# A change to a kernel

A Trainium2 kernel in raw Bass. Each change is traced through the code before it is run; then its result is given, and at the end why.

## The inputs

From the reference program:

~~~python
D_MODEL = 1024
BATCH = 1
SEQ = 512
DEPTH = 1
GRID_W = 64
PLE_DIM = 256
ATT_HEADS = 8
ATT_KV_HEADS = 2
HEAD_DIM = 128
Q_BLOCK = 128
ROPE_THETA = 10000.0
DN_HEADS = 8
DN_DK = 128
DN_DV = 128
CONV_K = 5
CHUNK = 64
EPS = 1e-6
ATT_W = ATT_HEADS * HEAD_DIM
KV_W = ATT_KV_HEADS * HEAD_DIM
DN_KW = DN_HEADS * DN_DK
DN_VW = DN_HEADS * DN_DV
IN_SIZES = (ATT_W, KV_W, KV_W, ATT_W,
            DN_KW, DN_KW, DN_VW, 2 * DN_HEADS, 2 * DN_HEADS, DN_VW,
            D_MODEL, D_MODEL)
IN_W = ATT_W + 2 * KV_W + ATT_W + 2 * DN_KW + DN_VW + 4 * DN_HEADS + DN_VW + 2 * D_MODEL
DEPTH_2 = 2
N_MIXERS = 2
SB_HEADS = 16
SB_HEAD_DIM = D_MODEL // SB_HEADS
DIFF_HEADS = 8
DIFF_HEAD_DIM = D_MODEL // (2 * DIFF_HEADS)
DIFF_V_DIM = 2 * DIFF_HEAD_DIM
ROPE_THETA_2 = 500000.0
ROT_DIM = DIFF_HEAD_DIM // 4
D_FF = -(-8 * D_MODEL // (3 * 256)) * 256
NEG_INF = -1e30
N_SB = (DEPTH_2 + 1) // 2
N_DIFF = DEPTH_2 // 2
_drawn_inputs = setup_inputs
def setup_inputs(seed=0):
    out = dict(first_inputs(seed))
    for name, value in second_inputs(seed + 1).items():
        if name != "x":
            out[name + "_2"] = value
    return out
def setup_inputs(seed=0):
    import zlib
    import numpy as np
    out = dict(_drawn_inputs(seed))
    spreads = {}
    factors = {'q_norm': 8.0,
     'k_norm': 8.0,
     'dn_norm': 3.491,
     'norm_post': 3.733,
     'ple_norm': 4.334,
     'attn_norm_2': 4.256,
     'q_norm_2': 8.0,
     'k_norm_2': 8.0,
     'lambda_q1_2': 4.366,
     'lambda_k1_2': 3.401,
     'lambda_q2_2': 3.251,
     'lambda_k2_2': 8.0,
     'sub_norm_2': 146.119,
     'ffn_norm_2': 4.393}
    for name, (base, spread) in spreads.items():
        noise = np.random.default_rng([zlib.crc32(name.encode()), seed]).standard_normal(out[name].shape)
        drawn = base * np.exp(spread * noise) if base else spread * noise
        out[name] = __import__('jax').numpy.asarray(drawn.astype(out[name].dtype))
    for name, factor in factors.items():
        out[name] = (out[name] * factor).astype(out[name].dtype)
    return out
~~~

## The kernel

This version passes the check below. Parts that the changes do not touch are left out, as marked.

~~~python
import math
from contextlib import ExitStack
import numpy as np
import concourse.bass as bass
from concourse import mybir
F32 = mybir.dt.float32
F32R = mybir.dt.float32r
I32 = mybir.dt.int32
ALU = mybir.AluOpType
ACT = mybir.ActivationFunctionType
AX_X = mybir.AxisListType.X
S = 512
# ... lines 13 to 25 left out
CONST_NAMES = ["ones", "ident", "blk64", "rot_b", "tri_u", "tri_l", "neg_tri_l", "neg_ones",
# ... lines 27 to 36 left out
PE_B, DV_B, AC_B, PO_B = 0.86, 0.69, 0.62, 1.25
# ... lines 38 to 49 left out
        self.kind, self.key, self.n = kind, key, n
# ... lines 51 to 53 left out
class Slots:
    def __init__(self, n):
        self.held, self.before, self.i = [False] * n, [None] * n, -1
    def ready(self):
        return not all(self.held)
    def take(self):
        n = len(self.held)
        i = next(j % n for j in range(self.i + 1, self.i + 1 + n) if not self.held[j % n])
        self.i, self.held[i] = i, True
        return i, self.before[i]
    def give(self, i, by):
        self.held[i], self.before[i] = False, by
# ... lines 66 to 69 left out
    def ready(self, n=1):
        return sum(not h and self.order.due(t) for h, t in zip(self.held, self.free_at)) >= n
    def take(self):
        i = min((i for i, h in enumerate(self.held) if not h), key=lambda i: self.free_at[i])
        self.held[i] = True
        b = self.ids[i]
        self.order.uses[b] += 1
        self.order.fills[b] += self.told
        u = Use(b, self.order.uses[b], self.order.fills[b])
        u.slot, u.t, u.home = i, self.free_at[i], self
        return u
    def give(self, u):
        self.held[u.slot] = False
        self.free_at[u.slot] = self.order.bank_free[u.b] = self.order.now
class Operand:
    def __init__(self, sem, hi, lo):
        self.sem, self.hi, self.lo = sem, hi, lo
        self.ready, self.seen, self.t = {}, set(), {}
class Order:
    def __init__(self):
        self.steps, self.at, self.count = [], {}, {}
        self.clock = {"PE": 0.0, "DV": 0.0, "AC": 0.0, "PO": 0.0, "DMA": 0.0}
# ... lines 92 to 94 left out
        self.now, self.margin, self.block = 0.0, MARGIN, 0
        self.pair_done, self.n_pair_marks, self.pair_t = {}, 0, {}
    def behind(self, *steps):
        self.now = max([self.now] + [s.t for s in steps if s])
    def due(self, t):
        return self.forced or t <= self.clock["PE"] - self.margin
    def add(self, kind, *key, cost=(), after=0.0, u=None):
        n = self.count[kind] = self.count.get(kind, 0) + 1
        st = Step(kind, key, n)
        self.steps.append(st)
        self.at[(kind,) + key] = st
        t = max(self.now, after)
        if u:
            st.u, t = u, max(t, u.t)
        if cost and cost[0][0] == "PE" and self.aside != (kind not in ("mul", "tok")):
            self.aside = not self.aside
            self.clock["PE"] += CHANGE
        for q, c in cost:
            t = self.clock[q] = max(self.clock[q], t + (HOP if cost[0][0] != "PE" or t > self.now else 0.0)) + c
            if q == "PE" and kind[:3] == "lv_":
                t += TAIL_32
        self.now = st.t = t
        return st
    def main(self, kind, *key, cost=(), after=0.0, u=None):
        self.now = self.clock["PE"]
        return self.add(kind, *key, cost=cost, after=after, u=u)
    def spawn(self, lane, gen):
        self.lanes.setdefault(lane, [[], 0.0, False, ""])[0].append(gen)
    def advance(self, lane):
        n = len(self.steps)
        self.now = max(lane[1], 0.0)
# ... lines 126 to 131 left out
        lane[1] = self.now
        return not lane[2]
    def step(self, force=False):
        moved = False
        names = sorted(self.lanes, key=lambda n: PRIORITY.get(n[:4], 3))
# ... lines 137 to 146 left out
    def runs(self, lane):
        return lane[0] and lane[1] <= self.clock["PE"] - self.margin and self.dry(lane, SLACK)
    def dry(self, lane, slack):
        return all(self.clock[q] <= self.clock["PE"] + slack for q in lane[3].split())
    def begins(self, lane):
        return max([lane[1]] + [self.clock[q] for q in lane[3].split() if q != "PE"])
    def drain(self, *names):
        n = 0
        while any(self.lanes[k][0] for k in (names or list(self.lanes)) if k in self.lanes):
# ... lines 156 to 172 left out
def arrange(o, n_pairs):
    main = Banks(o, [0, 1])
    def split(p, parts=range(4), half=None):
        if p >= n_pairs:
            return
        for a in parts:
            if half != 1:
                st = o.main("w_hi", p, a, cost=[("AC", AC_B)])
                st.after = o.pair_done.get(p - 2)
            if half != 0:
                o.pair_t[p] = o.main("w_lo", p, a, cost=[("DV", DV_B)], after=o.at["w_hi", p, a].t).t
                if a == 3 and p + 2 < n_pairs:
                    o.main("load", p + 2)
    def block(u, op, k, first, last, fine=True):
# ... lines 187 to 196 left out
        t = max(op.t.get(k, 0.0), u.t if first else 0.0, o.pair_t[p] if b == 0 else 0.0)
# ... lines 198 to 209 left out
    def gemm(op, K, done):
# ... lines 211 to 217 left out
        done(u)
        o.step()
    def gemm2(op, dones, banks=main):
        o.until(lambda: banks.ready(2))
        us = [banks.take() for _ in dones]
        o.clock["PE"] = max([o.clock["PE"]] + [u.t for u in us])
# ... lines 224 to 227 left out
        for u, done in zip(us, dones):
            done(u)
        o.step()
    def gemm_tok(op, done):
# ... lines 232 to 234 left out
        for tb in range(4):
# ... lines 236 to 239 left out
            o.clock["PE"] = max(o.clock["PE"], u.t, o.pair_t[p])
# ... lines 241 to 247 left out
            done(tb, u)
# ... lines 249 to 251 left out
    def low(op, k, kind, *key, then=None):
        t_hi = o.now
        def run():
            st = o.main(kind, *key, cost=[("DV", DV_B)], after=t_hi)
# ... lines 256 to 265 left out
        st = o.add(kind, *key, cost=cost, u=u)
# ... lines 267 to 270 left out
    raw_h, k_uses = Operand("u_lo", "u_h", "u_l"), []
    for a in range(4):
        o.clock["AC"] = max(o.clock["AC"], 6.0 + 2.1 * a)
        split(0, [a])
        for k in (2 * a, 2 * a + 1):
            st = o.main("u_x", k, cost=[("AC", AC_B), ("DV", DV_B)])
            raw_h.ready[k], raw_h.t[k] = ("u_lo", st.n), st.t
# ... lines 278 to 299 stand in the diff
        banked("ar_ss", key, cost=[("PE", PE_B), ("AC", AC_B), ("AC", AC_B)])
        o.behind(turned)
        yield "DV"
        o.add("ar_rot", key, cost=[("DV", DV_B), ("PO", PO_B)])
        yield "DV"
        iq, q_old = None, None
        if key[0] == "q":
            while not q_slots.ready():
                yield "DV"
            iq, q_old = q_slots.take()
# ... lines 310 to 322 stand in the diff
    us = [kbanks.take(), kbanks.take()]
    for k in range(KT):
        for u in us:
            block(u, raw_h, k, k == 0, k == KT - 1)
        if 2 <= k <= 5:
            o.main("norm_sq", k + 2, cost=[("AC", AC_B), ("DV", DV_B)])
    for u, key in zip(us, ("k0", "k1")):
# ... lines 330 to 334 left out
    o.pair_t[p] = o.at["w_lo", p, 0].t
    for tb in range(4):
        u = vbanks.take()
        o.clock["PE"] = max(o.clock["PE"], o.pair_t[p])
        for j in range(4):
            if (tb, j) == (2, 3):
                u_col = ring.take()
                o.main("h_col", cost=[("PE", 0.4)], u=u_col)
                ring.give(u_col)
            if (tb, j) == (1, 0):
                un = ring.take()
                t = o.main("norm", cost=[("PE", 0.9), ("AC", 1.3)], u=un).t
                ring.give(un)
                o.clock["DV"] = max(o.clock["DV"], t)
            st = o.main("tok", p, tb, j, cost=[("PE", 0.72)])
            st.u, st.op, st.p, st.tb, st.q, st.need = u, raw_h, p, tb, j, None
        u.t = o.clock["PE"]
        v_uses.append(u)
    t_pe, o.clock["PE"] = o.clock["PE"], t
    o.pair_done[p] = ("bank", u)
    o.block += 16
    for k in range(KT + 1):
        if k < KT:
            o.main("h_x", k, cost=[("DV", DV_B), ("AC", AC_B)])
        if k == 2:
            o.main("h_cp", cost=[("AC", 0.3)])
        if k in (4, 5, 6, 7):
            st = o.main("av_out", k - 4, cost=[("AC", 0.4)], after=v_uses[k - 4].t)
# ... lines 363 to 368 stand in the diff
        if k in (2, 4, 6, 8):
            split(p + 1, [k // 2 - 1], 1)
        if k:
# ... lines 372 to 381 stand in the diff
    u = ring.take()
# ... lines 383 to 389 stand in the diff
        u = scan_bank.take()
        o.add("gate_tr", cost=[("PE", 0.4)], u=u)
        scan_bank.give(u)
        yield "AC DV"
# ... lines 394 to 402 left out
        o.add("g_row", cost=[("DMA", 2.0)])
        t_row = o.now
        for d in range(2):
            o.now = t_row
            o.add("g_ld", 0, d, cost=[("DMA", 3.0)])
    o.spawn("decay", decay_lane())
    ua_slots, dz_slots = Slots(2), Slots(2)
    keep, work, acc, pads = Slots(2), Slots(1), Slots(2), Slots(4)
    kept, scan_last, ua_outs = {}, {}, [0, 0]
    taps, sigs = {"cv_kq": 0, "cv_v": 0}, {"cv_kq": 0, "cv_v": 0}
    def att_lane(hd):
        while ("ar_out", f"q{hd}") not in o.at:
            yield
        o.behind(o.at["ar_out", f"q{hd}"])
        iq, uo = o.at["ar_out", f"q{hd}"].iq, None
        for qb in range(5):
# ... lines 419 to 422 left out
            if qb > 1:
# ... lines 424 to 426 left out
                o.behind(o.at["at_t", hd, qb - 2])
                o.add("at_o", hd, qb - 2, cost=[("PE", 0.9)], u=uo)
            t = max(o.now, o.at["at_n", hd, qb - 1].t) if qb else o.now
            if qb:
                banked("at_t", hd, qb - 1, cost=[("PE", 0.45), ("AC", AC_B)])
                o.now = t
            if qb < 4:
                banked("at_s", hd, qb, cost=[("PE", PE_B), ("DV", DV_B), ("AC", AC_B)]).iq = iq
                yield "DV"
                o.add("at_n", hd, qb, cost=[("DV", 0.15), ("DV", 0.5)])
        o.behind(o.at["at_t", hd, 3])
# ... lines 438 to 440 left out
        q_slots.give(iq, o.at["at_s", hd, 3])
        while ("az_out", hd) not in o.at:
            yield "DV"
        o.behind(o.at["az_out", hd])
        st = o.add("at_m", hd, cost=[("DV", DV_B)])
        st.u, st.i = uo, o.at["az_out", hd].i
        ua_outs[st.i] += 1
        st.out_n = ua_outs[st.i]
        obank_att.give(uo)
        ua_slots.give(st.i, st)
    def silu_lane(kind, hd, u, i, old):
# ... lines 452 to 456 left out
        st = o.add(kind + "_out", hd, cost=[("DV", DV_B)])
        st.u, st.i = u, i
        main.give(u)
    def z_done(kind, hd, slots):
        def done(u):
            u.t = o.clock["PE"]
            i, old = slots.take()
            o.spawn("silu", silu_lane(kind, hd, u, i, old))
        return done
    def conv_done(i):
        def done(u):
# ... lines 468 to 471 left out
            o.spawn("con2" if i >= 16 else "conv", conv_lane(i, ip, st.t))
        return done
    def conv_lane(i, ip, t_in):
# ... lines 475 to 479 left out
        o.behind(a_old)
        lane = "cv_v" if what == "v" else "cv_kq"
        for j in range(5):
            st = o.add("cv_t", i, j, cost=[("DV", 0.8) if j else ("AC", AC_B)], after=t_in)
# ... lines 484 to 491 left out
        st = o.add("cv_act", i, cost=[("DV", DV_B)])
        st.ia, st.ip, st.lane, st.lane_n = ia, ip, lane, sigs[lane]
# ... lines 494 to 504 left out
        if what == "k":
# ... lines 506 to 508 left out
            o.behind(kept[hd][1])
        st = o.add("cv_sq", i, cost=[("AC", AC_B)])
        st.ia, st.ip = ia, ip
# ... lines 512 to 516 left out
        if what == "q" and hd:
            o.behind(o.at["pr_kk", hd - 1])
        st = banked("cv_r", i, cost=[("PE", PE_B), ("AC", AC_B), ("AC", AC_B)])
        st.ip = ip
        yield "DV"
        st = o.add("cv_n", i, cost=[("DV", DV_B)])
        st.ia, st.ip, st.hd, st.what = ia, ip, hd, what
        st.keep = kept[hd] if what == "k" else None
# ... lines 525 to 532 left out
    def prep_lane(hd):
# ... lines 534 to 539 left out
        o.behind(w_old, o.at["cv_n", hd], o.at["cv_n", 8 + hd])
        def add(kind, *key, cost, ring_=True, hold=False):
            st = banked(kind, *key, cost=cost, hold=hold) if ring_ else o.add(kind, *key, cost=cost)
            st.hd, st.keep, st.k_old, st.w_old = hd, ikeep, k_old, w_old
            return st
        for d in range(2):
            while ("g_ld", hd, d) not in o.at:
                yield
            o.behind(o.at["g_ld", hd, d])
            yield "DV"
            add("pr_g", hd, d, cost=[("AC", AC_B), ("DV", 4 * DV_S)], ring_=False)
            if hd < 7:
                t = o.now
                o.add("g_ld", hd + 1, d, cost=[("DMA", 4.0)])
                o.now = t
# ... lines 555 to 559 left out
        st = add("pr_kk", hd, cost=[("PE", 1.7), ("DV", 2 * DV_B), ("DV", 8 * DV_S), ("AC", 1.2)], hold=True)
        st.u2 = ring.take()
# ... lines 562 to 582 left out
        st = add("lv_p2", hd, cost=[("PE", 0.3), ("DV", 1.2)], hold=True)
        st.u2 = ring.take()
# ... lines 585 to 593 left out
        st = add("lv_q2", hd, cost=[("PE", 0.25), ("DV", 0.5)])
# ... lines 595 to 601 left out
        def add(kind, s, cost, banked_=True):
            st = banked(kind, hd, s, cost=cost, bank=scan_bank) if banked_ else o.add(kind, hd, s, cost=cost)
            st.hd, st.s, st.keep, st.ou = hd, s, ikeep, ou
            return st
# ... lines 606 to 632 left out
        st = o.add("on_a", hd, cost=[("AC", AC_B), ("AC", AC_B)])
        st.u = ou
# ... lines 635 to 639 left out
        st = banked("on_b", hd, cost=[("PE", PE_B), ("AC", AC_B), ("AC", AC_B), ("DV", DV_B), ("DV", DV_B)])
# ... lines 641 to 646 left out
        _, old = early.take()
# ... lines 648 to 655 left out
    def early_done(m):
        def done(u):
# ... lines 658 to 697 left out
        for which in ("ya", "yd"):
# ... lines 699 to 718 left out
        o.now = max(o.now, ld.t + 1.5)
        yield "AC"
        st = o.add("re_hi", which, k, cost=[("AC", AC_B)])
        st.i, st.ld = ld.i, ld
        yield "DV"
        st = o.add("re_lo", which, k, cost=[("DV", DV_B)])
        st.i = ld.i
        op = ya if which == "ya" else yd
        op.ready[k], op.t[k] = ("re_lo", st.n), st.t
# ... lines 728 to 748 left out
    def gate_done(which, m):
        def done(u):
# ... lines 751 to 755 left out
    for which in ("att", "dn"):
# ... lines 757 to 759 left out
    def ya_done(m):
        def done(u):
# ... lines 762 to 765 left out
    def yd_done(m):
        def done(u):
# ... lines 768 to 789 left out
        st = o.main("sq", name, k, cost=[("AC", AC_B)])
        st.src, st.k, st.name, st.first, st.i, st.adder = src, k, name, n == 0, n % 2, None
        st.old, st.last = s["free"][n % 2], s["add"] or ("sq", st.n)
# ... lines 793 to 801 left out
        st = o.main("rstd", name, cost=[("PE", PE_B), ("AC", AC_B), ("AC", AC_B)])
        st.u, st.name, st.last, st.tail = banks.take(), name, sums[name]["add"], sums[name]["tail"]
        banks.give(st.u)
        return st
    def y_done(m):
        def done(u):
# ... lines 808 to 816 left out
    def e_done(m):
        def done(u):
# ... lines 819 to 822 left out
    h.ready, h.seen = {}, set()
# ... lines 824 to 841 left out
    def z_done(m):
        def done(u):
# ... lines 844 to 861 left out
    h.ready, h.seen = {}, set()
    def feed(name, k):
        st = o.main("fd", name, k, cost=[("AC", AC_B)])
        st.k, st.name = k, name
# ... lines 866 to 892 left out
    def vproj(layer, j):
# ... lines 894 to 898 left out
        def done(tb, u):
# ... lines 900 to 904 left out
        while not all(key in o.at for key in ready):
# ... lines 906 to 910 left out
        st = o.add("os_lo", name, k, cost=[("DV", DV_B)])
        op.ready[k], op.t[k] = ("os_lo", st.n), st.t
    def out_proj(op, name):
# ... lines 914 to 919 left out
        def done(m):
# ... lines 921 to 933 left out
    def ffn(layer):
# ... lines 935 to 938 left out
        def g_done(k, half):
            def done(u):
# ... lines 941 to 948 left out
        def u_done(k, half):
            def done(u):
# ... lines 951 to 958 left out
        for half in range(2):
# ... lines 960 to 964 left out
            def d_done(m, half=half):
                def done(u):
# ... lines 967 to 980 left out
    qk, su, sp, wt = Slots(3), [Slots(1), Slots(1)], Slots(3), Slots(2)
# ... lines 982 to 984 left out
        while m not in qk_of:
# ... lines 986 to 1004 left out
        while m not in qk_of:
# ... lines 1006 to 1036 left out
        st = o.add("st_out", m, cost=[("DV", 0.6)])
        st.u = uo
# ... lines 1039 to 1046 left out
        iqk, old = qk.take()
# ... lines 1048 to 1086 left out
    qk, rope_tmp = Slots(3), Slots(2)
# ... lines 1088 to 1091 left out
    def rope2_lane(which, m, u, iqk, old):
        while not rope_tmp.ready():
            yield "DV"
        i, t_old = rope_tmp.take()
        o.behind(t_old)
        st = o.add("br_in", which, m, cost=[("DV", DV_B), ("AC", AC_B)], after=u.t)
        st.u, st.which, st.old, st.i = u, which, t_old, i
# ... lines 1099 to 1102 left out
        banked("br_rot", which, m, cost=[("PE", PE_B), ("DV", DV_B)]).i = i
# ... lines 1104 to 1108 left out
        st = o.add("br_out", which, m, cost=[("DV", DV_B), ("DV", DV_B)])
        st.which, st.iqk, st.old, st.i = which, iqk, old, i
        rope_tmp.give(i, st)
    def score_lane(m):
# ... lines 1113 to 1118 left out
        for qb in range(4):
# ... lines 1120 to 1123 left out
            o.now = 0.0
            o.behind(o.at["br_out", "q", m], o.at["br_out", "k", m], p_old)
# ... lines 1126 to 1129 left out
            o.spawn(f"dft{m % 2}", mix_lane(m, qb, ip, iat, at_old, iqk))
            yield "DV"
    def mix_lane(m, qb, ip, iat, at_old, iqk):
        f = (qb + 1) / 4
        o.behind(o.at["df_s", m, qb])
        yield "DV"
        st = o.add("df_p", m, qb, cost=[("DV", 0.15), ("DV", 0.15), ("DV", 0.15 + 0.3 * f), ("DV", 0.15 + 0.54 * f)])
        st.ip = ip
# ... lines 1138 to 1141 left out
        st = banked("df_t", m, qb, cost=[("PE", 0.11 * (qb + 1)), (engine, 0.2 + 0.5 * f)])
        st.ip, st.iat, st.old = ip, iat, at_old
# ... lines 1144 to 1151 left out
        o.behind(on_old)
        yield "AC PE"
        st = banked("df_o", m, cost=[("PE", 2.2), ("AC", AC_B), ("AC", AC_B)], bank=obk)
        st.iat, st.old = iat, on_old
# ... lines 1156 to 1161 left out
        st = o.add("df_out", m, cost=[("DV", DV_B)])
        on_slot.give(0, st)
    ob = Operand("os_lo", "ob_h", "ob_l")
    for m in range(KT):
        o.spawn("score", score_lane(m))
        behind = [("df_out", m)] + [("br_out", "k", 7)] * (m > 3) + [("v_out", 1, 3, 3)] * (m == 7)
        o.spawn("split", split_lane("ob", ob, m, behind))
    for m in range(KT):
        o.until(qk.ready)
        iqk, old = qk.take()
        qk_of[m] = iqk
        for which in "qk":
            def done(u, which=which, m=m, iqk=iqk, old=old):
                u.t = o.clock["PE"]
                if not m and which == "q":
                    rstd("attn1", ring)
                o.spawn("rop" + which, rope2_lane(which, m, u, iqk, old))
            gemm(h, KT, done)
# ... lines 1180 to 1183 left out
def build(nc, wstream, wba, consts, vecs, cossin, pos, xT, pT, outT):
# ... lines 1185 to 1187 left out
    steps, at = order.steps, order.at
    ctx = ExitStack()
    with ctx:
# ... lines 1191 to 1193 left out
        def sem(name):
            if name not in named:
                named[name] = ctx.enter_context(nc.semaphore(name))
            return named[name]
        filled = [sem(f"filled{b}") for b in range(8)]
# ... lines 1199 to 1205 left out
        with nc.sbuf_tensor("arena", [128, NA, S], F32) as arena:
            pass
        arena_r = sb("arena_r", [128, NA, S], F32R)
        with nc.sbuf_tensor("pad", [128, 2, S], F32) as pad:
            pass
        pad_r = sb("pad_r", [128, 2, S], F32R)
        with nc.sbuf_tensor("GS", [128, 2, S], F32) as GS:
            pass
        GS_r = sb("GS_r", [128, 2, S], F32R)
        with nc.sbuf_tensor("on_t", [128, 2, S], F32) as on_t:
            pass
        on_r = sb("on_r", [128, 2, S], F32R)
        with nc.sbuf_tensor("rv", [128, 2, 2, 128], F32) as rv:
            pass
        rv_r = sb("rv_r", [128, S], F32R)
        st = sb("st", [128, 2, 2, 128])
# ... lines 1222 to 1228 left out
        psum = [ps[:, i, :] for i in range(8)]
# ... lines 1230 to 1233 left out
        def A(i, n=None):
            return arena[:, i, :] if n is None else arena[:, i:i + n, :]
        def R(i):
            return arena_r[:, i, :]
        C = {n: cst[:, i, :] for i, n in enumerate(CONST_NAMES)}
# ... lines 1239 to 1263 left out
        wb = A(38, 2).rearrange("p a b -> p (a b)")
# ... lines 1265 to 1272 left out
        sq_acc, sq_tmp, h_rs, h_tmp, k_in = A(22), (A(23), A(24), A(20), A(26)), A(25), (A(20), A(26)), (A(23), A(24))
        HI["yd_l"] = [R(17)] + [R(35 + k) for k in range(6)] + [R(8)]
        HI["oa_h"] = [pad_r[:, 0, :], pad_r[:, 1, :], on_r[:, 0, :], on_r[:, 1, :]] + [R(34 + k) for k in range(4)]
        HI["ob_h"] = [GS_r[:, 0, :], GS_r[:, 1, :], rv_r[:, :]] + [R(i) for i in (39, 20, 21, 22)] + [HI["hh"][7]]
# ... lines 1277 to 1282 stand in the diff
                   for i in range(2)]
        B_of, G_of, TM = [A(18), A(19)], [A(20), on_t[:, 1, :]], A(21)
        TA, M64 = n64(TM[:, 0:256]), n64(TM[:, 256:512])
        (hB, hM), (hC0, hC1), (hT, hX) = ((n32(A(i)[:, 0:256]), n32(A(i)[:, 256:512])) for i in (22, 23, 24))
        hC, q_tile, acc_of, dz_of = (hC0, hC1), A(25), [A(38), X[1]], [A(26), A(40)]
        pad_of, on_o, on_e = [pad[:, 0, :], pad[:, 1, :], X[2], X[4]], A(39), on_t[:, 0, :]
        er_of = [on_t[:, 0, :], on_t[:, 1, :]]
        gate_of = {"att": [X[k] for k in (7, 4, 2, 1, 6, 5, 3, 0)], "dn": [A(27 + k) for k in range(KT)]}
        stage_of = {"ya": [A(26), A(35), A(36)], "yd": [A(26), on_t[:, 0, :], on_t[:, 1, :]]}
        pin, y_, e_ = A(18, 2), [A(9 + i) for i in range(8)], [A(i) for i in range(8)]
        z_of = [A(38), A(39)]
        SQ = {"y": (A(35), [A(36), A(37)], A(40)), "z": (A(35), [A(36), A(37)], A(40)),
              "attn0": (None, [A(35), A(36), A(37)], A(40)), "ffn0": (A(26), [A(27), A(28)], A(29)),
              "attn1": (A(39), [A(27), A(28)], A(40)), "ffn1": (A(26), [A(27), A(28)], A(29))}
        v8, o8 = wide(0, 8), [A(8 + i) for i in range(8)]
        qk_of = [(A(16), A(17)), (A(18), A(19)), (A(38), A(39))]
        sp_of, wt_of, su_of = ([A(i, 2) for i in ids] for ids in ((20, 22, 24), (26, 28), (30, 32)))
        cos2, sin2, cosk = A(37), A(38), st[:, :, :, :].rearrange("p a b n -> p (a b n)")
        rot_of = {"q": C["lev01"], "k": C["lev23"]}
        qk2_of = [(A(16), A(17)), (A(18), A(19)), (A(23), A(24))]
        br_tmp = [(A(20), A(21), A(22)), (pad[:, 0, :], pad[:, 1, :], on_t[:, 0, :])]
        pp_of, at_of = [A(25, 2), A(27, 2)], [A(29, 4), A(33, 4)]
        f_sl, f_pr = [A(22), A(23)], [A(24), A(25)]
# ... lines 1306 to 1312 left out
        X01 = [A(9 * i + 3, 2).rearrange("p d (c n) -> p d c n", c=4) for i in range(2)]
        B01 = A(18, 2).rearrange("p d (c n) -> p d c n", c=4)
# ... lines 1315 to 1318 left out
        def level_mask(s):
            a = 64 * (s % 2)
            m = C[("lev01", "lev23", "lev4i")[s // 2]][:, a:a + 64].rearrange("p (d n) -> p d n", d=2)
# ... lines 1322 to 1329 left out
        def ar_in_done(name):
            if name[0] == "k":
                return sem("ar_in"), int(name[1]) + 1
            u = at["ar_in", name].u
# ... lines 1334 to 1340 left out
        class Waits:
            def __init__(self, engine):
                self.engine, self.seen = engine, {}
            def wait_ge(self, s, n):
                if self.seen.get(id(s), 0) < n:
                    self.seen[id(s)] = n
                    self.engine.wait_ge(s, n)
        def sync(sp):
# ... lines 1349 to 1358 left out
            sp.dma_start(A(36, 2), cossin).then_inc(sem("ld_rest"), 16)
            for q in steps:
                if q.kind == "load":
                    p = q.key[0]
                    sp.wait_ge(sem("w_lo"), 4 * (p - 1))
                    sp.dma_start(raw[:, p % 2, :], wstream[p]).then_inc(sem(f"ld_w{p % 2}"), 16)
                elif q.kind == "at_m":
                    hd = q.key[0]
                    sp.wait_ge(drained[q.u.b], q.u.n)
# ... lines 1368 to 1376 stand in the diff
                    sp.dma_start(spill3[:, m, :], X[7]).then_inc(sem("eg_out"), 16)
                elif q.kind == "eg_ld":
                    m = q.key[0]
                    if m == 0:
# ... lines 1381 to 1423 left out
                elif q.kind == "trig_load":
                    u = at["xo", "ffn0", 1, 7].u
                    sp.wait_ge(drained[u.b], u.n)
                    sp.dma_start(A(32).bitcast(I32), pos).then_inc(sem("ld_pos"), 16)
# ... lines 1428 to 1433 left out
        def tensor(pe):
            w = Waits(pe)
            def mm(out, lhsT, rhs, start, stop):
                return pe.matmul(out, lhsT, rhs, start=start, stop=stop, skip_group_check=True)
            def tr(out, in_):
                return pe.transpose(out, in_, C["ident"])
            w.wait_ge(sem("ld_vec"), 32)
            for q in steps:
                kind = q.kind
                if kind == "mul":
# ... lines 1444 to 1446 left out
                    if q.p in (0, 2) and q.j == 0:
                        w.wait_ge(sem("w_lo"), 4 * q.p + q.b // 4 + 1)
                    elif q.b == 0 and q.j == 0:
                        w.wait_ge(sem("w_lo"), 4 * (q.p + 1))
# ... lines 1451 to 1464 left out
                elif kind == "tok":
# ... lines 1466 to 1468 left out
                    if q.q == 0 and q.tb == 0:
                        w.wait_ge(sem("w_lo"), 4 * (q.p + 1))
# ... lines 1471 to 1483 left out
                elif kind == "norm":
                    w.wait_ge(sem("norm_add"), 7)
                    mm(psum[q.u.b][:, :], C["ones"], sq_acc, True, True).then_inc(filled[q.u.b], 1)
                elif kind == "h_col":
                    w.wait_ge(sem("norm_rs"), 1)
                    for tb in range(4):
                        i = mm(psum[q.u.b][:, tb:tb + 1], h_rs[:, tb * 128:tb * 128 + 128], C["ident"][:, 0:1], tb == 0,
                               tb == 3)
                    i.then_inc(filled[q.u.b], 1)
                elif kind == "ar_ss":
                    u = q.u
# ... lines 1495 to 1501 stand in the diff
                        w.wait_ge(drained[q.u.b], q.u.n - 1)
                    o = psum[q.u.b][0:32, :]
                    for k in range(KT):
# ... lines 1505 to 1509 left out
                elif kind == "gate_tr":
                    t = at["gate_mm",].u
# ... lines 1512 to 1514 left out
                    rows = A(40)[0:32, :]
                    for tb in range(4):
                        i = pe.transpose(psum[q.u.b][:, tb * 32:tb * 32 + 32], rows[:, tb * 128:tb * 128 + 128],
                                         C["ident"][0:32, 0:32])
                    i.then_inc(filled[q.u.b], 1)
                elif kind == "gate_cum":
# ... lines 1521 to 1523 left out
                    for tb in range(4):
                        mm(cum[:, tb, 0:8], C["tri_u"], g3(graw)[:, tb, 0:8], tb == 0, False)
                        mm(cum[:, tb, 8:16], C["tri_l"], g3(graw)[:, tb, 8:16], False, False)
                    mm(b[:, 128:192], C["ones"], graw, False, True).then_inc(filled[q.u.b], 1)
# ... lines 1528 to 1551 left out
                elif kind == "at_o":
# ... lines 1553 to 1557 left out
                    if q.n == 1:
                        for j in range(4):
                            t = at["av_out", j].u
# ... lines 1561 to 1566 left out
                elif kind == "cv_r":
# ... lines 1568 to 1571 left out
                    mm(psum[u.b][:, :], C["ones"], pad_of[q.ip], True, True).then_inc(filled[u.b], 1)
# ... lines 1573 to 1721 left out
                elif kind == "on_b":
# ... lines 1723 to 1727 left out
                    mm(psum[u.b][:, :], C["ones"], on_e, True, True).then_inc(filled[u.b], 1)
                elif kind == "rstd" and q.last:
                    u, (acc, tmp, _) = q.u, SQ[q.name]
# ... lines 1731 to 1733 left out
                    i = mm(psum[u.b][:, :], C["ones"], acc, True, not q.tail)
                    if q.tail:
                        w.wait_ge(sem("sq"), q.tail.n)
                        i = mm(psum[u.b][:, :], C["ones"], tmp[q.tail.i], False, True)
                    i.then_inc(filled[u.b], 1)
                elif kind == "sq_mm":
# ... lines 1740 to 1743 left out
                    i = mm(psum[u.b][:, :], C["ones"], SQ["attn0"][1][q.i], k == 0, k == 7)
                    i.then_inc(filled[u.b] if k == 7 else sem("sq_mm"), 1)
                elif kind == "rs_col":
                    u, rs = q.u, SQ[f"attn{q.key[0]}"][2]
# ... lines 1748 to 1750 left out
                    for tb in range(4):
                        i = mm(psum[u.b][:, tb:tb + 1], rs[:, tb * 128:tb * 128 + 128], C["ident"][:, 0:1], tb == 0,
# ... lines 1753 to 1769 left out
                elif kind == "st_w":
# ... lines 1771 to 1777 left out
                    for b in range(2):
                        i = mm(psum[u.b + b][:, 0:n], C["neg_tri_l"], sp[:, b, 0:n], False, kb == 3)
                    if kb < 3:
                        w.wait_ge(sem("st_sum"), at["st_su", m, kb + 1].n)
                        for b in range(2):
                            i = mm(psum[u.b + b][:, 128:n], C["neg_ones"], su_of[m % 2][:, b, kb * 128 + 128:S], False,
# ... lines 1784 to 1809 left out
                elif kind == "br_ss":
# ... lines 1811 to 1814 left out
                    mm(psum[u.b][:, :], C["blk64"], br_tmp[q.i][1], True, True).then_inc(filled[u.b], 1)
# ... lines 1816 to 1853 left out
                elif kind == "df_n":
# ... lines 1855 to 1859 left out
                    mm(psum[u.b][:, :], C["ones"], er_of[1], True, True).then_inc(filled[u.b], 1)
        def vector(dve):
# ... lines 1862 to 1868 left out
            dve.tensor_copy(ident_r[:, :], C["ident"]).then_inc(sem("setup"), 1)
# ... lines 1870 to 1873 left out
            for q in steps:
                kind = q.kind
                if kind == "w_lo":
                    p, a = q.key
                    c = slice(a * 512, a * 512 + 512)
                    w.wait_ge(sem("w_hi"), at["w_hi", p, a].n)
                    tt(spl[:, p % 2, 1, c], raw[:, p % 2, c], spl[:, p % 2, 0, c].bitcast(F32), ALU.subtract) \
                        .then_inc(sem("w_lo"), 1)
# ... lines 1882 to 1888 left out
                elif kind == "u_x":
# ... lines 1890 to 1893 left out
                elif kind == "h_x":
# ... lines 1895 to 1904 left out
                elif kind == "ar_k":
# ... lines 1906 to 1908 left out
                elif kind == "h_set":
                    ts(qw, V("q_norm"), 128.0 ** -0.5, None, ALU.mult).then_inc(sem("setup"), 1)
                    w.wait_ge(sem("ld_rest"), 48)
                    dve.tensor_copy(wb_hi, wb_raw).then_inc(sem("setup"), 1)
                    dve.tensor_copy(mask_r[:, 0:128], C["neg_ge"]).then_inc(sem("setup"), 1)
                    dve.tensor_copy(mask_r[:, 128:130], C["neg64"][:, 0:2]).then_inc(sem("setup"), 1)
# ... lines 1915 to 1925 stand in the diff
                    w.wait_ge(sem("ar_sum"), q.n)
                    w.wait_ge(sem("ar_rs"), at["ar_ss", name].n)
                    if q.q_old:
                        full(q.q_old.u)
                    dst = q_of[q.iq] if name[0] == "q" else kT[int(name[1])]
                    tt(dst, t_, rs, ALU.mult).then_inc(sem("ar_out"), 1)
                elif kind == "gate_mm":
                    full(q.u)
                    tt(A(40)[0:32, :], psum[q.u.b][0:32, :], h_rs[0:32, :], ALU.mult).then_inc(drained[q.u.b], 1)
# ... lines 1935 to 2035 left out
                elif kind == "lv_0":
                    w.wait_ge(sem("lv_c"), 4 * q.hd + 1)
                    tt(hX, C["lev4i"][:, 64:96].unsqueeze(1).to_broadcast([128, 8, 32]), hC0, ALU.subtract) \
# ... lines 2039 to 2141 left out
                elif kind == "sq" and q.adder == "sq_dve":
                    acc, tmp, _ = SQ[q.name]
                    w.wait_ge(sem("sq"), q.n)
                    w.wait_ge(sem(q.last[0]), q.last[1])
                    tt(acc, acc, tmp[q.i], ALU.add).then_inc(sem("sq_dve"), 1)
# ... lines 2147 to 2226 left out
                elif kind == "trig_a":
                    w.wait_ge(sem("ld_pos"), 16)
                    dve.tensor_copy(A(33), A(32).bitcast(I32)).then_inc(trig.sem, trig.up())
                    w.wait_ge(trig.sem, trig.n)
                    ts(A(33), A(33), V("invf"), None, ALU.mult).then_inc(trig.sem, trig.up())
                elif kind == "trig_b":
                    i, j = q.key
                    kq, dst, quarter = ((A(34), sin2, 0.0), (A(35), cos2, 0.25))[i]
                    w.wait_ge(trig.sem, trig.n)
                    if j == 0:
                        ts(kq, A(33), 1.0 / TWO_PI, quarter, ALU.mult, ALU.add).then_inc(trig.sem, trig.up())
                        w.wait_ge(trig.sem, trig.n)
                        ts(kq, kq, MAGIC, None, ALU.add).then_inc(trig.sem, trig.up())
                    elif j == 1:
                        ts(kq, kq, MAGIC, None, ALU.subtract).then_inc(trig.sem, trig.up())
                        w.wait_ge(trig.sem, trig.n)
                        stt(out=dst, in0=kq, scalar=-PI_A, in1=A(33), op0=ALU.mult, op1=ALU.add) \
# ... lines 2244 to 2255 left out
                elif kind == "lambda":
                    kk = A(34)
# ... lines 2258 to 2271 left out
                    ts(rot_of["q"], C["rot_b"], q2w, None, ALU.mult).then_inc(sem("rope_c"), 1)
                    ts(rot_of["k"], C["rot_b"], V("k2"), None, ALU.mult).then_inc(sem("rope_c"), 1)
# ... lines 2274 to 2283 left out
                elif kind == "br_out":
                    t_, rs, r_ = br_tmp[q.i]
                    w.wait_ge(sem("br_cos"), at[("br_rot",) + q.key].n)
                    empty(at[("br_rot",) + q.key].u)
                    tt(t_, t_, r_, ALU.add).then_inc(sem("br_sum"), 1)
# ... lines 2289 to 2292 left out
                    tt(qk2_of[q.iqk][q.which == "k"], t_, rs, ALU.mult).then_inc(sem("br_out"), 1)
# ... lines 2294 to 2326 left out
        def scalar(act):
# ... lines 2328 to 2343 left out
            def rstd_of(u, out, n, width=S):
                full(u)
                f(out, psum[u.b][:, 0:width], ACT.Ln, scale=1.0 / n, bias=eps).then_inc(drained[u.b], 1)
                empty(u)
                return f(out, out, ACT.Exp, scale=-0.5)
# ... lines 2349 to 2370 left out
            for q in steps:
                kind = q.kind
                if kind == "w_hi":
# ... lines 2374 to 2383 left out
                    copy(spl[:, p % 2, 0, c], raw[:, p % 2, c]).then_inc(sem("w_hi"), 1)
# ... lines 2385 to 2389 left out
                elif kind == "u_x":
# ... lines 2391 to 2394 left out
                elif kind == "norm":
                    w.wait_ge(sem("setup"), 2)
                    rstd_of(q.u, h_rs, 1024).then_inc(sem("norm_rs"), 1)
                elif kind == "h_cp":
                    u = at["h_col",].u
                    full(u)
                    copy(rs_col, psum[u.b][:, 0:4]).then_inc(drained[u.b], 1)
                elif kind == "h_x":
# ... lines 2403 to 2405 left out
                elif kind == "av_out":
                    tb = q.key[0]
                    full(q.u)
                    empty(at["h_col",].u)
# ... lines 2410 to 2420 stand in the diff
                    t_, r_, rs = ar_tmp
                    name = q.key[0]
                    full(q.u)
                    if q.old:
                        w.wait_ge(sem("ar_out"), q.old.n)
                    if q.n == 3:
                        w.wait_ge(sem("setup"), 3)
# ... lines 2428 to 2434 stand in the diff
                    full(u)
                    f(g3(beta), db, ACT.Exp, scale=-1.0).then_inc(sem("gate_eb"), 1)
                    empty(u)
# ... lines 2438 to 2484 left out
                elif kind == "cv_r":
                    rstd_of(q.u, pad_of[q.ip], 1).then_inc(sem("cv_rs"), 1)
# ... lines 2487 to 2542 left out
                elif kind == "on_b":
                    rstd_of(q.u, on_e, 128).then_inc(sem("on_rs"), 1)
# ... lines 2545 to 2555 left out
                elif kind == "re_hi":
# ... lines 2557 to 2563 left out
                    w.wait_ge(sem(f"re_ld{q.i}"), 16 * ((q.ld.n - 1) // 3 + 1))
# ... lines 2565 to 2592 left out
                elif kind == "sq":
                    acc, tmp, _ = SQ[q.name]
# ... lines 2595 to 2607 left out
                    f(acc if acc is not None and q.first else tmp[q.i], src, ACT.Square).then_inc(sem("sq"), 1)
                elif kind == "rstd":
                    rstd_of(q.u, SQ[q.name][2], 1024).then_inc(sem("rstd"), 1)
# ... lines 2611 to 2679 left out
                elif kind == "br_ss":
                    rstd_of(q.u, br_tmp[q.i][1], 64).then_inc(sem("br_rs"), 1)
# ... lines 2682 to 2705 left out
                elif kind == "df_n":
                    rstd_of(q.u, er_of[1], 128).then_inc(sem("df_rs"), 1)
        def gpsimd(po):
            w = Waits(po)
            tt = po.tensor_tensor
            for a in [K[n] for K in keep_of for n in ("X0", "X1")] + [TM[:, 0:256]]:
                i = po.memset(a, 0.0)
            i.then_inc(sem("dn_zero"), 1)
            w.wait_ge(sem("ld_rest"), 48)
# ... lines 2715 to 2722 stand in the diff
                    LG, K, e0, D = G_of[d], keep_of[q.keep], (d * 8 + hd) * 4, B_of[d]
                    w.wait_ge(sem("pr_eg"), at["pr_g", hd, d].n)
                    if q.k_old:
# ... lines 2726 to 2730 left out
                    tt(g4(D), g4(D), bc4(C["tri_u" if d == 0 else "tri_l"]), ALU.mult).then_inc(sem("pr_ld"), 1)
# ... lines 2732 to 2756 left out
                elif kind == "sq" and q.adder == "sq_pool":
                    acc, tmp, _ = SQ[q.name]
                    w.wait_ge(sem("sq"), q.n)
                    w.wait_ge(sem(q.last[0]), q.last[1])
                    tt(acc, acc, tmp[q.i], ALU.add).then_inc(sem("sq_pool"), 1)
                elif kind == "st_p":
                    sp = sp_of[at[("st_z",) + q.key].isp][:, :, 0:128]
                    w.wait_ge(sem("st_sp"), q.n)
                    tt(sp, sp, C["strict_u"].unsqueeze(1).to_broadcast([128, 2, 128]), ALU.mult) \
# ... lines 2766 to 2777 left out
                elif kind == "br_rot":
# ... lines 2779 to 2782 left out
                    t_ = br_tmp[q.i][0]
                    tt(t_, t_, cos2 if q.key[0] == "q" else cosk, ALU.mult).then_inc(sem("br_cos"), 1)
# ... lines 2785 to 2790 left out
def shape_constants():
# ... lines 2792 to 2794 left out
    m = {"ident": one(r == c), "ones": np.ones((128, 128), np.float32), "blk64": one(r // 64 == c // 64),
         "rot_b": one((c == r + 8) & (r % 64 < 8)) - one((r == c + 8) & (c % 64 < 8)),
         "tri_u": one(r <= c), "tri_l": one(r >= c), "neg_tri_l": -one(r >= c),
         "neg_ones": -np.ones((128, 128), np.float32), "strict_u": one(r < c), "neg_ge": -1e30 * one(r >= c),
# ... lines 2799 to 2818 left out
def lay_out(a):
    out = []
    blocks = []
    def fm(w, c0, n=1, k0=0, k1=None):
        k1 = w.shape[0] // 128 if k1 is None else k1
        for m in range(n):
            for k in range(k0, k1):
# ... lines 2826 to 2859 left out
    for i in range(2):
# ... lines 2861 to 2869 left out
        for k0, k1 in ((0, OUT_FIRST), (OUT_FIRST, 8)):
            fm(a["w_out_2"][i], 0, 8, k0, k1)
# ... lines 2872 to 2889 left out
    for name, key in (("q_norm", "q_norm"), ("k_norm", "k_norm"), ("dn_norm", "dn_norm"), ("sub_norm", "sub_norm_2")):
        put(name, a[key][0][:, None])
    for name, key in (("q2", "q_norm_2"), ("k2", "k_norm_2")):
# ... lines 2893 to 2896 left out
    for name, key in (("lq1", "lambda_q1_2"), ("lk1", "lambda_k1_2"), ("lq2", "lambda_q2_2"), ("lk2", "lambda_k2_2")):
# ... lines 2898 to 2903 left out
def kernel(**inputs):
    import concourse.bacc as _bacc
    from concourse.bass_utils import run_bass_kernel_spmd as _run
    a = {k: np.asarray(v) for k, v in inputs.items()}
# ... lines 2908 to 2925 left out
~~~

## The check

Each version is built for the chip and then run in the instruction-level simulator with its race detector on. The run must end, and the outputs must be finite and agree with the reference within bounds. A version can fail by a data race, a semaphore race, a deadlock, NaN or inf, wrong values, a read of memory that it has not written, or a refusal by the build. The simulator fills memory that was never written with NaN and refuses most reads of bytes that still belong to an earlier tile.

## Change 1, to the kernel above

~~~diff
--- before.py
+++ after.py
@@ -278,22 +278,28 @@
         for k in range(2 * a - 4, 2 * a - 2):
             if k >= 0:
                 o.main("norm_sq", k, cost=[("AC", AC_B), ("DV", DV_B)])
-    rope_tmp, q_slots = Slots(1), Slots(2)
-    def rope_lane(key, u):
-        while key[0] == "k" and ("ar_k", key) not in o.at:
-            yield
-        yield "AC"
-        while not rope_tmp.ready():
-            yield "AC"
-        i, old = rope_tmp.take()
+    rope_tmp, k1_tmp, q_slots = Slots(1), Slots(1), Slots(2)
+    rope_tmp.n = k1_tmp.n = 0
+    def rope_in(key, u):
+        tmp = k1_tmp if key == "k1" else rope_tmp
+        tmp.taken, old = tmp.take()
         o.behind(old)
         st = o.add("ar_in", key, cost=[("AC", AC_B), ("AC", AC_B)], after=u.t)
         st.u, st.old = u, old
+        t_in, turned = o.now, o.add("ar_dma", key, cost=[("DMA", 4.0)])
+        tmp.n += 1
+        turned.u, turned.done = u, ("ar_dma1" if key == "k1" else "ar_dma", 32 * tmp.n)
+        o.now = t_in
+    def rope_lane(key, u):
+        tmp = k1_tmp if key == "k1" else rope_tmp
         if key[0] == "q":
+            yield "AC"
+            while not tmp.ready():
+                yield "AC"
+            rope_in(key, u)
             u.home.give(u)
-        t_in, turned = o.now, o.add("ar_dma", key, cost=[("DMA", 4.0)])
-        turned.u = u
-        o.now = t_in
+        i, turned = tmp.taken, o.at["ar_dma", key]
+        o.behind(o.at["ar_in", key])
         yield "PE"
         while not ring.ready():
             yield "PE"
@@ -310,13 +316,13 @@
             o.behind(q_old)
         st = o.add("ar_out", key, cost=[("DV", DV_B), ("DV", DV_B)])
         st.iq, st.q_old = iq, q_old
-        rope_tmp.give(i, st)
+        tmp.give(i, st)
     def a_rope(key):
         def done(u):
             u.t = o.clock["PE"]
             if key[0] == "k":
                 k_uses.append(u)
-            o.spawn("rope", rope_lane(key, u))
+            o.spawn("rope1" if key == "k1" else "rope", rope_lane(key, u))
         return done
     kbanks = Banks(o, [side[3], side[4]])
     o.pair_t[0] = o.at["w_lo", 0, 0].t
@@ -363,6 +369,14 @@
             st.u = v_uses[k - 4]
             vbanks.give(st.u)
         if k == 1:
+            for i, u in enumerate(k_uses):
+                st = o.main("ar_k", f"k{i}", cost=[("DV", DV_B)])
+                st.u = u
+                kbanks.give(u)
+        if k in (2, 3):
+            o.now = o.at["ar_k", f"k{k - 2}"].t
+            rope_in(f"k{k - 2}", k_uses[k - 2])
+        if k == 2:
             o.main("h_set", cost=[("DV", 1.2)])
         if k in (1, 3, 5, 7):
             split(p + 1, [k // 2], 0)
@@ -372,10 +386,6 @@
             st = o.main("h_low", k - 1, cost=[("DV", DV_B)], after=o.at["h_x", k - 1].t)
             h.ready[k - 1], h.t[k - 1] = ("h_lo", st.n), st.t
     o.pair_t[p + 1] = o.at["w_lo", p + 1, 0].t
-    for i, u in enumerate(k_uses):
-        st = o.main("ar_k", f"k{i}", cost=[("DV", DV_B)])
-        st.u = u
-        kbanks.give(u)
     ring.held[0], ring.free_at[0] = False, o.bank_free[side[0]]
     main.free_at, obank.free_at = [o.bank_free[b] for b in main.ids], [o.bank_free[side[5]]]
     o.clock["PE"] = t_pe
@@ -383,7 +393,6 @@
     o.main("gate_mm", cost=[("PE", 5.6), ("DV", 0.7)], u=u)
     ring.give(u)
     obank_att, scan_bank = Banks(o, [side[3]]), Banks(o, [side[4]])
-    print({k: round(v, 1) for k, v in o.clock.items()}, [(k, round(v.t, 1)) for k, v in o.at.items() if k[0] in ("u_x", "norm", "h_x", "ar_k", "gate_mm", "av_out", "h_col","w_hi","w_lo","ld")])
     def decay_lane():
         o.behind(o.at["gate_mm",])
         yield "PE"
@@ -1277,6 +1286,7 @@
         for name in ("oa", "ob"):
             HI[name + "_l"] = [R(8 + k) for k in range(KT)]
         kT, vtok, q_of, ar_tmp = [A(27), A(28)], wide(29, 2), [A(31), A(32)], (A(33), A(34), A(35))
+        tmp_of = {"k1": (on_t[:, 1, :], A(22), A(32))}
         cosA, sinA = A(36), A(37)
         att_p, att_pt, ua = X[0], X[3].rearrange("p (k q) -> p k q", k=4), X[5:7]
         keep_of = [{n: A(9 * i + j) for j, n in enumerate(("k", "v", "kt", "X0", "X1", "AT0", "AT1", "qe0", "qe1"))}
@@ -1368,9 +1378,10 @@
                     sp.dma_start(spill[:, hd, :], ua[q.i]).then_inc(sem(f"ua_out{q.i}"), 16)
                 elif q.kind == "ar_dma":
                     sp.wait_ge(*ar_in_done(q.key[0]))
-                    t_, r_ = ar_tmp[0:2]
-                    sp.dma_start(r_[0:128:2, :], t_[1:128:2, :]).then_inc(sem("ar_dma"), 16)
-                    sp.dma_start(r_[1:128:2, :], t_[0:128:2, :]).then_inc(sem("ar_dma"), 16)
+                    t_, r_ = tmp_of.get(q.key[0], ar_tmp)[0:2]
+                    turn_sem = sem(at["ar_dma", q.key[0]].done[0])
+                    sp.dma_start(r_[0:128:2, :], t_[1:128:2, :]).then_inc(turn_sem, 16)
+                    sp.dma_start(r_[1:128:2, :], t_[0:128:2, :]).then_inc(turn_sem, 16)
                 elif q.kind == "eg_out":
                     m = q.key[0]
                     sp.wait_ge(sem("eg_sig"), 2 * (m + 1))
@@ -1495,7 +1506,7 @@
                     if u.n > 1:
                         w.wait_ge(drained[u.b], u.n - 1)
                     w.wait_ge(*ar_in_done(q.key[0]))
-                    mm(psum[u.b][:, :], C["ones"], ar_tmp[2], True, True).then_inc(filled[u.b], 1)
+                    mm(psum[u.b][:, :], C["ones"], tmp_of.get(q.key[0], ar_tmp)[2], True, True).then_inc(filled[u.b], 1)
                 elif kind == "gate_mm":
                     w.wait_ge(sem("setup"), 7)
                     if q.u.n > 1:
@@ -1915,11 +1926,12 @@
                     w.wait_ge(sem("setup"), 4)
                     tt(wb_lo, wb_raw, wb_hi.bitcast(F32), ALU.subtract).then_inc(sem("setup"), 1)
                 elif kind == "ar_rot":
-                    w.wait_ge(sem("ar_dma"), 32 * q.n)
-                    tt(ar_tmp[1], ar_tmp[1], sinA, ALU.mult).then_inc(sem("ar_sin"), 1)
+                    done, r_ = at["ar_dma", q.key[0]].done, tmp_of.get(q.key[0], ar_tmp)[1]
+                    w.wait_ge(sem(done[0]), done[1])
+                    tt(r_, r_, sinA, ALU.mult).then_inc(sem("ar_sin"), 1)
                 elif kind == "ar_out":
                     name = q.key[0]
-                    t_, r_, rs = ar_tmp
+                    t_, r_, rs = tmp_of.get(name, ar_tmp)
                     w.wait_ge(sem("ar_cos"), at["ar_rot", name].n)
                     w.wait_ge(sem("ar_sin"), at["ar_rot", name].n)
                     tt(t_, t_, r_, ALU.add).then_inc(sem("ar_sum"), 1)
@@ -2410,11 +2422,11 @@
                     f(vtok[:, tb, :], psum[q.u.b][:, 0:256], ACT.Identity, scale=rs_col[:, tb:tb + 1]) \
                         .then_inc(drained[q.u.b], 1)
                 elif kind == "ar_in" and q.key[0][0] == "k":
-                    t_, r_, rs = ar_tmp
                     i = int(q.key[0][1])
                     empty(q.u)
                     if q.old:
                         w.wait_ge(sem("ar_out"), q.old.n)
+                    t_, r_, rs = tmp_of.get(q.key[0], ar_tmp)
                     f(rs, k_in[i], ACT.Square)
                     f(t_, k_in[i], ACT.Identity, scale=V("k_norm")).then_inc(sem("ar_in"), 1)
                 elif kind == "ar_in":
@@ -2428,7 +2440,7 @@
                     f(rs, psum[q.u.b][:, :], ACT.Square)
                     f(t_, psum[q.u.b][:, :], ACT.Identity, scale=qw).then_inc(drained[q.u.b], 1)
                 elif kind == "ar_ss":
-                    rstd_of(q.u, ar_tmp[2], 128).then_inc(sem("ar_rs"), 1)
+                    rstd_of(q.u, tmp_of.get(q.key[0], ar_tmp)[2], 128).then_inc(sem("ar_rs"), 1)
                 elif kind == "gate_act":
                     u = at["gate_tr",].u
                     db = psum[u.b][:, 0:128].rearrange("p (t n) -> p t n", t=4)[:, :, 0:16]
@@ -2715,8 +2727,8 @@
             for q in steps:
                 kind = q.kind
                 if kind == "ar_rot":
-                    t_ = ar_tmp[0]
-                    w.wait_ge(sem("ar_dma"), 32 * q.n)
+                    done, t_ = at["ar_dma", q.key[0]].done, tmp_of.get(q.key[0], ar_tmp)[0]
+                    w.wait_ge(sem(done[0]), done[1])
                     tt(t_, t_, cosA, ALU.mult).then_inc(sem("ar_cos"), 1)
                 elif kind == "pr_e":
                     hd, d = q.key
~~~

### Trace

1. The hunks, in order.
- Planner, `rope_lane`: new `k1_tmp` slot; `rope_in` split out; `turned.done` names `ar_dma` or new `ar_dma1` with count `32 * tmp.n`.
- `tmp.give(i, st)`; k1 spawned on lane `rope1`.
- h loop: `ar_k` k0/k1 moved to trip 1, `rope_in` for k0/k1 at trips 2, 3, `h_set` moved from trip 1 to trip 2.
- Old `ar_k` block removed; `print` removed.
- `tmp_of["k1"] = (on_t[:, 1, :], A(22), A(32))`: t_, r_, rs.
- Sync `ar_dma`, PE `ar_ss`, DVE `ar_rot` and `ar_out`, ACT `ar_in` (k) and `ar_ss`, Pool `ar_rot`: k1 uses the new buffers and `done`.

2. Planner. Trip 1 adds `ar_k` k0, k1. Trip 2 reads `o.at["ar_k", "k0"]`, present. `rope_tmp.take()` gives slot 0, old None, done = ("ar_dma", 32). Trip 3: `k1_tmp`, old None, done = ("ar_dma1", 32). `ar_in` counts: k0 is n=1, k1 n=2, first q n=3, so `ar_in_done` (`int(name[1]) + 1`) and `if q.n == 3` still match. The q lanes share lane `rope` behind k0 and wait for `tmp.ready()`. `h.ready` and `split` calls are untouched. The lane-advance code and the loop in which `a_rope` is called are left out.

3. Semaphore counts. `ar_dma`: k0 two DMAs → 32; first q → 64; eighth q → `32 * 9` = 288. Each q's DMA follows its `ar_in`, which waits `ar_out` of the previous holder, so only one pair is in flight per semaphore. `ar_dma1` sees two DMAs and a wait for 32, the full count. `ar_sin`, `ar_cos`, `ar_rs`, `ar_out` are each incremented by one engine in step order; the first three are waited through `at[..., name].n`, `ar_out` in ACT's `ar_in` through `q.old.n`. `ar_sum` waits `q.n`, one increment per `ar_out`. The counts agree.

4. Can the earlier `ar_k`/`ar_in` form a cycle? `ar_k` on DVE at trip 1 needs the k banks, filled by PE before the `tok` loop; its body is left out. ACT `ar_in` does `empty(q.u)`, waiting for that DVE step, which sits earlier in `steps`. Sync waits `ar_in` ≥ 1 and ≥ 2 in step order; later `load` steps queue behind, and their waiters are later steps. Every printed wait points backward in `steps`. `h_set` at trip 2 supplies `setup` 3 to 7, waited by the first q `ar_in` and `gate_mm`, both later. No cycle in the printed lines.

5. k1's r_ is A(22), which is also `sq_acc` and `hB/hM`. Writer: the sync DMA after `ar_in` ≥ 2. Last reader of `sq_acc`: PE `norm` matmul. Chain: matmul → `filled` → ACT `rstd_of` does `full(u)` at `norm`, earlier in ACT's queue than `ar_in` k1 → `ar_in` increment → sync wait → DMA. The DVE sums into `sq_acc` precede the matmul through `norm_add` ≥ 7. That hazard closes on `full(u)`. Later use of A(22) as `hB` is in left-out prep code.

6. k1's t_ is `on_t[:, 1, :]`, also `G_of[1]`, `er_of[1]`, `stage_of["yd"]`. ACT writes it with `f(t_, k_in[i], ACT.Identity, ...)`, a float32 SBUF output, legal. All reads of k1 (DMA, Pool `ar_rot`, DVE `ar_out`) use the same name and follow the write through `ar_in` 2 and `ar_dma1` 32. The DMA partition steps of 2 match those on A(33). The next writer is `pr_g` for d=1, added by `prep_lane`; its waits are left out. In the old code nothing of the rope lived there, so no printed line ties that write to `ar_out` k1. This stays an open risk that the printed lines cannot settle.

7. k1's rs is A(32), which is `q_of[1]`. ACT `ar_in` writes the square; PE `ar_ss` reads after `ar_in` ≥ 2; ACT `rstd_of` writes Ln after `full(u)`, then `empty(u)`, then Exp in place with `ar_rs`; DVE `ar_out` k1 reads `rs` after `ar_rs`. `f(rs, ...)` carries no increment of its own; the increment is on the following `f(t_, ...)`. The Trainium skill, page PSUM — Partial Sum Buffer, states that ScalarE's queue is strict FIFO and that engine-attached increments fire on completion; the later activation's increment covers the pair.

8. Next writer of A(32): `ar_out` of the second q head. `q_slots.take()` gives slot 0 first, slot 1 second, with `q_old` None. The line is `tt(dst, t_, rs, ALU.mult)` with dst = `q_of[1]` on DVE. Question: is it ordered behind the DVE read of A(32) in `ar_out` k1? Waits before it: `ar_cos`, `ar_sin`, `ar_sum`, `ar_rs` of the q. Its `ar_in` on ACT waited `ar_out` ≥ `q.old.n`, where old is the first q's `ar_out`. If k1's `ar_out` step precedes the first q's, that count includes k1, and the chain ar_out → ACT `ar_in` → PE → ACT `ar_rs` → DVE closes it. k1's lane starts with `ar_in` and `ar_dma` already placed, while q0 needs k0's `ar_out`, a full projection and its own chain, and q1 another. The lane `rope1` has prefix `rope`, the same priority key `n[:4]`. So k1's `ar_out` lands first in the planner's timing, and the hazard closes on `w.wait_ge(sem("ar_out"), q.old.n)`.

9. Moved accesses to `k_in` = (A(23), A(24)), which are also `sq_tmp[0:2]`. `ar_k` now writes them at trip 1. All `norm_sq` steps come before `norm`; the adds end at `norm_add` 7, known to PE, then ACT, then `norm_rs`. DVE `h_x` at trips 0 and 1 uses `h_rs` ahead of `ar_k`; its wait line is left out. `h_tmp` is A(20), A(26), disjoint from `k_in`. ACT reads `k_in` after `empty(q.u)`, ordered by `drained`.

10. Moved writes of k0 to A(33), A(35) by ACT at trip 2 and A(34) by DMA. Earlier they came after the whole h loop. Question: does anything still live there during the loop, such as `u_h`, `u_l` (read by PE `tok`) or `wb_raw`? The definitions of those are left out. `wb` is A(38, 2); `cossin` is A(36, 2). For A(32), `on_t[:, 1]` the same question holds. In step order `h_set` follows `ar_in` k0 in trip 2, so any `wb_raw` overlap with A(33..35) would clobber; the printed `wb = A(38, 2)` points away from that. ACT at trip 2 has passed `h_cp` (`full` of `h_col`, issued at `tok` (2, 3)), while `tok` tb=3 may still run; only an unseen overlap would make this a fault.

11. Banks: `kbanks.give(u)` moved earlier, yet side[3] and side[4] are next reused only by `obank_att`, `scan_bank`, created later, with `drained` counts unchanged. `setup` 7 for `gate_mm` is still reached before it. `V("k_norm")` is read earlier by ACT; ACT is already behind PE's `ld_vec` 32 wait through `full(u)` at `norm`. One new semaphore; no new allocation.

12. Weighing. No printed line gives a certain fault. Counts agree, waits point backward, A(22) closes on `full(u)`. The riskiest new access that the printed code decides is the reuse of A(32) as `q_of[1]`, closed by `w.wait_ge(sem("ar_out"), q.old.n)`. The open risks are the later write to `on_t[:, 1, :]` as `G_of[1]` and the left-out tenants of A(32..35); either would show as a data race. The forecast on the printed lines is a pass, with a race as the main alternative.

Verdict before the run: it passes the check (chance of passing: 57 in 100).

### Result

The version passed the check. It also gave the right result on a Trainium2 chip.

## Why change 1 passed

A near version failed with a data race:

~~~text
RaceCondition: Single-core race (core 0)
WRITE(arena) without proper synchronization with prior op WRITE(arena) which is Pool instruction #7, but this WRITE is only synchronized with Pool instructions through #4.
Prior Instruction I-20972 :  PL Memset out=[dt.float32@arena_set+6144:[[20992, 128], [1, 512]]] mode=Const constant=0 
Current Instruction I-17709 : ACT Activation wait:S[drained6]>=1 out=[dt.float32@arena_set+6144:[[20992, 128], [1, 512]]] in=[dt.float32@arena_set+12288:[[20992, 128], [1, 512]], 0, 1, 0] func=ActivationFunctionType.Square 
~~~

From that version to this one:

~~~diff
--- before.py
+++ after.py
@@ -1287,5 +1287,5 @@
             HI[name + "_l"] = [R(8 + k) for k in range(KT)]
         kT, vtok, q_of, ar_tmp = [A(27), A(28)], wide(29, 2), [A(31), A(32)], (A(33), A(34), A(35))
-        tmp_of = {"k1": (A(21), A(22), A(12))}
+        tmp_of = {"k1": (on_t[:, 1, :], A(22), A(32))}
         cosA, sinA = A(36), A(37)
         att_p, att_pt, ua = X[0], X[3].rearrange("p (k q) -> p k q", k=4), X[5:7]
~~~

The change could most easily have broken in the choice of scratch for k1. For k1, ACT's `ar_in` waits only on `empty(q.u)`, since `q.old` is None, so the buffers must have no unordered earlier writer.

The message shows such a writer. With 512 elements a slot, offset 6144 is A(12) and 12288 is A(24), which is `k_in[1]`. I-17709 is therefore `f(rs, k_in[i], ACT.Square)` with rs = A(12). A(12) is also `keep_of[1]["X0"]` (9 + 3), which Pool clears at its start with `po.memset(a, 0.0)`, I-20972. Those memsets signal only `dn_zero`, and `ar_in` does not wait on it.

The rule comes from the message and agrees with the Trainium skill, page Trainium Architecture — The Big Picture: engines synchronize only through semaphores, so two engines writing the same bytes need a chain between them.

The memsets cover A(3), A(4), A(12), A(13) and half of A(21). The line `tmp_of = {"k1": (on_t[:, 1, :], A(22), A(32))}` stays clear of all five, as `ar_tmp` does in both passing versions. The near version's t_ = A(21) is `TM` and would likely race the same way (the message reports only A(12), and A(21) was not tried alone). A(22) is ordered behind the `norm` matmul by `full(u)`.

The trace in hindsight. Steps 5, 7 and 8 carried the forecast: A(22) closes on `full(u)`, and A(32) on `w.wait_ge(sem("ar_out"), q.old.n)`. The count 32 × 9 = 288 holds. The trace never compared k1's buffers with Pool's opening memsets, the place where the near version failed. Step 6 (next writer of `on_t[:, 1, :]`), step 9 (the `h_x` wait), step 10 (tenants of A(32) to A(35)) and step 11 ("reused only by") rested on left-out lines. Step 8 rested on estimated planner order, step 7 on an inference from queue order. The simulator reported no race at the open places of steps 6 and 10; the chip run gave the right result.

To carry over. When a change borrows a slot of a shared arena as scratch in raw Bass, list every alias of that slot and every earlier reader and writer, start-up memsets on other engines included. Check that a semaphore chain or, for an earlier access of the same engine, an explicit drain orders the new first write behind each.
